# A change to a kernel

A Trainium2 kernel in Tile. Each change is traced through the code before it is run; then its result is given, and at the end why.

## The inputs

From the reference program:

~~~python
D_MODEL = 1024
BATCH = 1
SEQ = 256
DEPTH = 2
GRID_W = 64
CTX_LEN = 256
NORM_EPS = 1e-6
N_MOD = 6
RET_HEADS = 4
RET_DK = 128
RET_DV = 256
RET_QK = RET_HEADS * RET_DK
RET_V = RET_HEADS * RET_DV
RET_CHUNK = 128
ROPE_BASE = 10000.0
CONV_W = 512
CONV_K = 3
POOL_WINDOWS = (2, 4, 8, 16)
POOL_GROUPS = 4
POOL_GDIM = 128
POOL_W = POOL_GROUPS * POOL_GDIM
N_BRANCH = 3
IN_SPLITS = (RET_QK, RET_QK, RET_V, RET_V, CONV_W, CONV_W, CONV_W, POOL_W, N_BRANCH * D_MODEL)
IN_WIDTH = 2 * RET_QK + 2 * RET_V + 3 * CONV_W + POOL_W + N_BRANCH * D_MODEL
N_GROUPS = 4
EXP_PER_GROUP = 4
N_EXPERTS = N_GROUPS * EXP_PER_GROUP
TOP_K_INNER = 2
D_FF_EXPERT = 512
kernel_name = 'hybrid_retention_conv_pool_hmoe_dit'
_drawn_inputs = setup_inputs
def setup_inputs(seed: int = 0) -> dict:
    key = jax.random.key(seed)
    ks = jax.random.split(key, 26)
    f32 = jnp.float32
    def nrm(k, shape, scale):
        return jax.random.normal(k, shape, f32) * scale
    D = D_MODEL
    decay_base = jnp.log(2.0 ** jnp.arange(5, 5 + RET_HEADS, dtype=f32) - 1.0)
    return {
        'x': nrm(ks[0], (BATCH, SEQ, D), 1.0),
        'c': nrm(ks[1], (BATCH, D), 1.0),
        'ctx': nrm(ks[2], (BATCH, CTX_LEN, D), 1.0),
        'c_ctx': nrm(ks[3], (D,), 1.0),
        'w_ada': nrm(ks[4], (DEPTH, D, N_MOD * D), 0.5 * D ** -0.5),
        'b_ada': nrm(ks[5], (DEPTH, N_MOD * D), 0.02),
        'norm1': 1.0 + nrm(ks[6], (DEPTH, D), 0.05),
        'norm2': 1.0 + nrm(ks[7], (DEPTH, D), 0.05),
        'w_in': nrm(ks[8], (DEPTH, D, IN_WIDTH), D ** -0.5),
        'ret_decay': decay_base[None, None, :] + nrm(ks[9], (DEPTH, 2, RET_HEADS), 0.1),
        'conv_w': nrm(ks[10], (DEPTH, CONV_K, CONV_W), CONV_K ** -0.5),
        'pool_w': nrm(ks[11], (DEPTH, POOL_GROUPS, POOL_GDIM, POOL_GDIM), POOL_GDIM ** -0.5),
        'pool_scale': 1.0 + nrm(ks[12], (DEPTH, POOL_W), 0.1),
        'w_ret_out': nrm(ks[13], (DEPTH, RET_V, D), RET_V ** -0.5),
        'w_conv_out': nrm(ks[14], (DEPTH, CONV_W, D), CONV_W ** -0.5),
        'w_pool_out': nrm(ks[15], (DEPTH, POOL_W, D), POOL_W ** -0.5),
        'w_o': nrm(ks[16], (DEPTH, D, D), D ** -0.5),
        'w_rg': nrm(ks[17], (DEPTH, D, N_GROUPS), D ** -0.5),
        'b_rg': nrm(ks[18], (DEPTH, N_GROUPS), 0.01),
        'w_re': nrm(ks[19], (DEPTH, D, N_EXPERTS), D ** -0.5),
        'b_re': nrm(ks[20], (DEPTH, N_EXPERTS), 0.01),
        'w1': nrm(ks[21], (DEPTH, N_EXPERTS, D, D_FF_EXPERT), D ** -0.5),
        'w3': nrm(ks[22], (DEPTH, N_EXPERTS, D, D_FF_EXPERT), D ** -0.5),
        'w2': nrm(ks[23], (DEPTH, N_EXPERTS, D_FF_EXPERT, D), D_FF_EXPERT ** -0.5),
        'final_norm': 1.0 + nrm(ks[24], (D,), 0.05),
    }
def setup_inputs(seed=0):
    import zlib
    import numpy as np
    out = dict(_drawn_inputs(seed))
    spreads = {}
    factors = {'b_rg': 7.793, 'b_re': 23.523}
    for name, (base, spread) in spreads.items():
        noise = np.random.default_rng([zlib.crc32(name.encode()), seed]).standard_normal(out[name].shape)
        drawn = base * np.exp(spread * noise) if base else spread * noise
        out[name] = jnp.asarray(drawn.astype(out[name].dtype))
    for name, factor in factors.items():
        out[name] = (out[name] * factor).astype(out[name].dtype)
    return out
~~~

## The kernel

This version passes the check below. Parts that the changes do not touch are left out, as marked.

~~~python
import numpy as np
import concourse.bass as bass
import concourse.tile as tile
from concourse import mybir
F32 = mybir.dt.float32
F32R = mybir.dt.float32r
BF = mybir.dt.bfloat16
F16 = mybir.dt.float16
I32 = mybir.dt.int32
AF = mybir.ActivationFunctionType
OP = mybir.AluOpType
AX = mybir.AxisListType
PSUM = bass.MemoryType.PSUM
DRAM = bass.MemoryType.DRAM
P = 128
D = 1024
KD = D // P
S = 256
NL = 2
H = 4
FF = 512
NE = 16
EPS = 1e-6
RSCALE = float(np.float32(128.0) ** np.float32(-0.5))
WIN = (2, 4, 8, 16)
PIECES = 88
NOVF = (7, 7)
GROUPS = ((2,) * 8, (2,) * 4)
YB = (4, 2)
PRE = (2,2)
POP = (3, 3)
GTB = 5
RATE = (0.6,0.4)
RAW, SPL = 4, 4
RAWX = (10,10)
AHEAD = 1
RUN = 2
BUB = (range(22, 24), range(0))
TR = (range(20,24),range(0))
MIX = (range(8, 22), range(8, 20))
NOWSPLIT = ((), (0, 2), (0, 2), (0, 2))
V_BADA, V_N1, V_N2, V_PS, V_CW, V_BR, V_WR = 0, 96, 112, 128, 132, 144, 164
V_W = 324
C_ID, C_DC, C_FN, C_EX, C_OV, C_CV, C_SL, C_A = 0, 128, 144, 152, 168, 172, 188, 190
C_SW, C_IO, C_RC, C_RS, C_IC, C_W = 190, 318, 830, 1086, 1342, 1406
def split_tile(nc, pool, shape, src, tag, bufs):
    hi = pool.tile(shape, F32R, name=tag + "h", tag=tag + "h", bufs=bufs)
    lo = pool.tile(shape, F32R, name=tag + "l", tag=tag + "l", bufs=bufs)
    nc.scalar.copy(hi, src)
    nc.vector.tensor_sub(lo, src, hi.bitcast(F32))
    return hi, lo
def trunk(tc, io):
    nc = tc.nc
    es = []
    def pool(name, bufs=1, **kw):
        cm = tc.tile_pool(name=name, bufs=bufs, **kw)
        return cm, cm.__enter__()
    def close(cm):
        cm.__exit__(None, None, None)
    cm_c, cst = pool("const", side="right")
    cm_w, ring = pool("ring", side="right")
    cm_p, ps = pool("ps", space=PSUM)
    cm_d, dram = pool("scratch", space=DRAM)
    def mm_ps(shape, dt=F32):
        return ps.tile(shape, dt, name="mm", tag="mm", bufs=4)
    def st_ps(shape, dt=F32):
        return ps.tile(shape, dt, name="st", tag="st", bufs=2)
    def y_ps(shape, dt=F32):
        return ps.tile(shape, dt, name="yy", tag="yy", bufs=2)
    con = cst.tile([P, C_W], F32, name="con")
    vec = cst.tile([P, NL, V_W], F32, name="vec")
    pw = cst.tile([P, NL, 4, P], F32, name="pw")
    nc.sync.dma_start(con[:, :C_A], io["con"][:, :C_A])
    cv = con[:, C_CV:C_CV + 16].rearrange("p (k v) -> p k v", v=2)
    tri = cst.tile([P, 2, P], BF, name="tri")
    ident = con[:, C_ID:C_ID + P]
    swap = con[:, C_SW:C_SW + P]
    iota = con[:, C_IO:C_IO + P]
    iotan = con[:, C_IO:C_IO + 2 * S]
    ropec = con[:, C_RC:C_RC + S]
    ropes = con[:, C_RS:C_RS + S]
    invc = con[:, C_IC:C_IC + 64].rearrange("p (g c) -> p g c", g=4)
    tokid = cst.tile([P, 4], F32, name="tokid")
    def late_consts():
        nc.sync.dma_start(con[:, C_A:], io["con"][:, C_A:])
        nc.sync.dma_start(pw, io["pw"])
        nc.gpsimd.iota(tokid, pattern=[[P, 4]], base=0, channel_multiplier=1,
                       allow_small_or_imprecise_dtypes=True)
        nc.vector.tensor_scalar(tri[:, 0], iota, tokid[:, 0:1], None, op0=OP.is_gt)
        nc.vector.memset(tri[:, 1], 1.0)
    ones = cst.tile([P, 1], F32, name="ones")
    nc.vector.memset(ones, 1.0)
    neghalf = cst.tile([P, 4], F32, name="neghalf")
    nc.vector.memset(neghalf, -0.5)
    mods = [cst.tile([P, 6 * KD, 2], F32, name=f"mod{l}") for l in range(NL)]
    sc_a = [[cst.tile([P, KD, 2], F32, name=f"sca{l}{i}") for i in range(2)] for l in range(NL)]
    sv = cst.tile([P, KD, 2], F32, name="sv")
    se = cst.tile([P, KD, 2], F32, name="se")
    nc.scalar.activation(se, cv, AF.Exp, scale=-1.0)
    nc.vector.tensor_scalar(se, se, 1.0, None, op0=OP.add)
    nc.vector.reciprocal(se, se)
    nc.vector.tensor_mul(sv, cv, se)
    svr = cst.tile([P, KD, 4], F32R, name="svr")
    nc.vector.tensor_copy(svr[:, :, 0:2], sv)
    nc.vector.tensor_sub(svr[:, :, 2:4], sv, svr[:, :, 0:2].bitcast(F32))
    more = []
    turns = [0]
    def load(src):
        t = None
        if more:
            xp, n = more[-1]
            if turns[0] % (RAW + n) < n:
                t = xp.tile([P, D], F32, name="rawx", tag="rawx", bufs=n)
            turns[0] += 1
        if t is None:
            t = ring.tile([P, D], F32, name="raw", tag="raw", bufs=RAW)
        nc.sync.dma_start(t, src)
        return t
    ahead = []
    def wsplit(src):
        return split_tile(nc, ring, [P, D], ahead.pop(0) if ahead else load(src), "w", SPL)
    def mm3(out, st, mv, start, stop):
        nc.tensor.matmul(out, st[0], mv[0], start=start, stop=False)
        nc.tensor.matmul(out, st[0], mv[1], start=False, stop=False)
        nc.tensor.matmul(out, st[1], mv[0], start=False, stop=stop)
    def ada_now(g, tmp):
        n4 = 4 if NOWSPLIT[g] else 2
        p_ = mm_ps([n4, 512])
        for i in range(4):
            src = io["wada0"][g, i]
            if i in NOWSPLIT[g]:
                ops = [(svr, 4, a) for a in wsplit(src)]
            else:
                ops = [(sv, 2, load(src))]
            for k in range(2):
                kk = 2 * i + k
                for st, m, w in ops:
                    nc.tensor.matmul(p_[0:m], st[:, kk], w[:, k * 512:k * 512 + 512], start=kk == 0 and w is ops[0][2],
                                     stop=kk == KD - 1 and w is ops[-1][2], skip_group_check=True)
        r = tmp.tile([4, 512], F32, name="arow", tag="arow", bufs=2)
        nc.scalar.copy(r[0:n4], p_)
        q = st_ps([P, 4, 2])
        for c in range(4):
            nc.tensor.matmul(q[:, c], r[0:n4, c * P:(c + 1) * P], con[0:n4, C_SL:C_SL + 2], start=True, stop=True)
        n = 4 * g
        nc.vector.tensor_add(mods[0][:, n:n + 4], q, vec[:, 0, V_BADA + 2 * n:V_BADA + 2 * n + 8].rearrange(
            "p (c v) -> p c v", v=2))
    part = {}
    dones = []
    def ada(l, i):
        g, hf = divmod(i, 2)
        w = load(io["wada"][l * 48 - 16 + i]).rearrange("p (k n) -> p k n", k=4)
        if hf == 0:
            part[l] = [cst.tile([P, 256], F32, name=f"acc{v}", tag=f"acc{v}", bufs=2) for v in range(2)]
        acc = part[l]
        for v in range(2):
            for k in range(4):
                s = sv[:, 4 * hf + k, v:v + 1]
                if hf == 0 and k == 0:
                    nc.vector.tensor_scalar(acc[v], w[:, k], s, None, op0=OP.mult)
                else:
                    nc.vector.scalar_tensor_tensor(acc[v], w[:, k], s, acc[v], op0=OP.mult, op1=OP.add)
        if hf == 1:
            def done():
                q = st_ps([P, 2, 2])
                for c in range(2):
                    for v in range(2):
                        nc.tensor.matmul(q[:, c, v:v + 1], acc[v][:, c * P:(c + 1) * P], ones,
                                         start=True, stop=True)
                n = 2 * g
                nc.vector.tensor_add(mods[l][:, n:n + 2], q,
                                     vec[:, l, V_BADA + 2 * n:V_BADA + 2 * n + 4].rearrange(
                                         "p (c v) -> p c v", v=2))
            dones.append(done)
    def ada_pe(l, g, tmp):
        w = [load(io["wada"][l * 48 - 16 + 2 * g + hf]).rearrange("p (k n) -> p k n", k=4) for hf in range(2)]
        def go():
            p_ = mm_ps([2, 256])
            for k in range(KD):
                nc.tensor.matmul(p_, sv[:, k], w[k // 4][:, k % 4], start=k == 0, stop=k == KD - 1)
            r = tmp.tile([2, 256], F32, name="prow", tag="prow", bufs=2)
            nc.scalar.copy(r, p_)
            q = st_ps([P, 2, 2])
            for c in range(2):
                nc.tensor.transpose(q[:, c], r[:, c * P:(c + 1) * P], ident[0:2, 0:2])
            n = 2 * g
            nc.vector.tensor_add(mods[l][:, n:n + 2], q, vec[:, l, V_BADA + 2 * n:V_BADA + 2 * n + 4].rearrange(
                "p (c v) -> p c v", v=2))
        return go
    def ada_scale(l, i):
        v0 = (V_N1, V_N2)[i]
        nc.vector.scalar_tensor_tensor(
            sc_a[l][i], mods[l][:, (3 * i + 1) * KD:(3 * i + 2) * KD], 1.0,
            vec[:, l, v0:v0 + 16].rearrange("p (k v) -> p k v", v=2), op0=OP.add, op1=OP.mult)
    queue = []
    credit = [0.0]
    def fill(n):
        while dones:
            dones.pop(0)()
        credit[0] += n
        while credit[0] >= 1.0:
            credit[0] -= 1.0
            if queue:
                queue.pop(0)()
    def fill_all():
        while queue or dones:
            fill(1)
    def q_ada(l, groups):
        for g in groups:
            for i in range(2):
                queue.append(lambda i=2 * g + i: ada(l, i))
            if g in (7, 19):
                queue.append(lambda i=g // 12: (fill(0), ada_scale(l, i)))
    ND = 2 * S - 1
    dg = dram.tile([NL * H, 2, ND], F32, name="dg")
    dw = dram.tile([NL * H, 2, P * ND], F32, name="dw")
    def decays(tp):
        q = NL * H
        rd = con[0:q, C_DC:C_DC + 2]
        t0 = tp.tile([q, 2], F32, name="t0")
        t1 = tp.tile([q, 2], F32, name="t1")
        lg = tp.tile([q, 2], F32, name="lg")
        nc.vector.tensor_scalar(t0, rd, -1.0, None, op0=OP.mult)
        nc.vector.tensor_tensor(t0, t0, rd, op=OP.min)
        nc.scalar.activation(t1, t0, AF.Exp)
        nc.scalar.activation(t1, t1, AF.Ln, bias=1.0)
        nc.vector.tensor_scalar(t0, rd, 0.0, None, op0=OP.min)
        nc.vector.tensor_sub(lg, t0, t1)
        dl = tp.tile([q, 3, ND], F32, name="dl")
        nc.gpsimd.iota(dl[:, 0], pattern=[[1, ND]], base=1 - S, channel_multiplier=0,
                       allow_small_or_imprecise_dtypes=True)
        nc.gpsimd.tensor_scalar(dl[:, 1], dl[:, 0], 0.0, None, op0=OP.is_ge)
        nc.gpsimd.tensor_scalar(dl[:, 2], dl[:, 0], 0.0, None, op0=OP.is_le)
        ev = [tp.tile([q, 2, ND], F32, name=f"ev{i}") for i in range(2)]
        for i, sg in enumerate((1.0, -1.0)):
            nc.gpsimd.tensor_scalar(ev[i][:, 0], dl[:, 0], sg, 0.0, op0=OP.mult, op1=OP.max)
            nc.gpsimd.tensor_scalar(ev[i][:, 1], dl[:, 0], sg, float(S), op0=OP.mult, op1=OP.add)
            nc.scalar.activation(ev[i], ev[i], AF.Exp, scale=lg[:, i:i + 1])
            nc.gpsimd.tensor_tensor(ev[i][:, 0], ev[i][:, 0], dl[:, 1 + i], op=OP.mult)
        nc.gpsimd.tensor_tensor(ev[0], ev[0], ev[1], op=OP.add)
        nc.gpsimd.tensor_scalar(ev[0], ev[0], RSCALE, 0.0, op0=OP.mult, op1=OP.add)
        nc.gpsimd.dma_start(dg, ev[0])
    def spread(l, h):
        i = l * H + h
        with tc.issue_after(normed[0].ins):
            nc.scalar.dma_start(dw[i].rearrange("m (p j) -> p m j", j=ND),
                                dg[i].unsqueeze(0).to_broadcast([P, 2, ND]))
    def table(tab, l, h):
        src = dw[l * H + h, :, P - 1:P - 1 + P * (ND - 1)].rearrange("m (p j) -> p m j", j=ND - 1)
        nc.scalar.dma_start(tab, src[:, :, 0:3 * P])
    class Rms:
        def __init__(self, tmp, n):
            self.tmp, self.n, self.nt = tmp, n, n // P
            self.acc = tmp.tile([P, n], F32, name="sqa", tag="sqa", bufs=1)
        def add(self, k, x):
            if k == 0:
                nc.scalar.activation(self.acc, x, AF.Square)
                return
            sq = self.tmp.tile([P, self.n], F32, name="sq", tag="sq", bufs=2)
            nc.scalar.activation(sq, x, AF.Square)
            nc.vector.tensor_add(self.acc, self.acc, sq)
        def total(self):
            p_ = y_ps([P, 4])
            for t in range(self.nt):
                nc.tensor.matmul(p_[:, t:t + 1], self.acc[:, t * P:(t + 1) * P], ones, start=True, stop=True)
            return p_
        def column(self):
            tmp, nt = self.tmp, self.nt
            p_ = self.total()
            ms = tmp.tile([P, 4], F32, name="ms", tag="ms", bufs=1)
            nc.vector.tensor_scalar(ms[:, :nt], p_[:, :nt], 1.0 / D, EPS, op0=OP.mult, op1=OP.add)
            r = tmp.tile([P, 4], F32, name="rs", tag="rs", bufs=1)
            nc.gpsimd.tensor_tensor(r[:, :nt], ms[:, :nt], neghalf[:, :nt], op=OP.pow)
            return r
        def finish(self):
            r = self.column()
            b = st_ps([P, self.n])
            for t in range(self.nt):
                nc.tensor.transpose(b[:, t * P:(t + 1) * P], r[:, t:t + 1].to_broadcast([P, P]), ident)
            return b
    class RmsP(Rms):
        def __init__(self, tmp, work, n):
            self.tmp, self.work, self.n, self.nt = tmp, work, n, n // P
            self.acc = tmp.tile([P, 4], F32, name="sqc", tag="sqc", bufs=1)
        def add(self, k, x):
# ... lines 286 to 288 left out
            sq = self.work.tile([P, self.n], F32, name="sq", tag="sq", bufs=3)
# ... lines 290 to 294 left out
            def sums(s=self.s, k=k):
                for t in range(self.nt):
                    nc.tensor.matmul(self.p[:, t:t + 1], s[:, t * P:(t + 1) * P], ones, start=k < RUN and t == 0,
                                     stop=k == KD - 1 and t == self.nt - 1, skip_group_check=True)
# ... lines 299 to 303 left out
        def total(self):
            return self.acc
    def rstd(tmp, x, n):
        r = Rms(tmp, n)
        for k in range(KD):
            r.add(k, x[:, k])
        return r.finish()
    normed = [None]
    def mix_norm(l, tmp, hT, x, b):
        for s, n in ((0, 2),) if l < NL - 1 else ((1, 1), (0, 1)):
            for k in range(KD):
                c = slice(s * S, (s + n) * S)
                h = tmp.tile([P, n * S], F32, name="hf", tag="hf", bufs=4)
# ... lines 317 to 328 left out
    def mixers(l, xsrc, x):
        last = l == NL - 1
        N = S if last else 2 * S
# ... lines 332 to 336 left out
        def nextw(k=KD):
            while len(ready) <= AHEAD:
                i = next(piece, None)
                if i is None:
                    break
                ready.append(wsplit(io["wmix"][l, i]))
            h, lo = ready.pop(0)
            return (h.rearrange("p (k n) -> p k n", k=k), lo.rearrange("p (k n) -> p k n", k=k))
        def proj(w, act, k0, nk, lo, n, ko=0):
            p_ = mm_ps([P, n])
            for k in range(nk):
                mm3(p_, (w[0][:, k0 + k], w[1][:, k0 + k]),
                    (act[0][:, ko + k, lo:lo + n], act[1][:, ko + k, lo:lo + n]), k == 0, k == nk - 1)
            return p_
        cm_a, mixa = pool(f"mixa{l}")
        hT = [mixa.tile([P, KD, 2 * S], F32R, name=f"hT{i}") for i in range(2)]
# ... lines 353 to 356 left out
        yr = [mixb.tile([P, KD, N], F32R, name=f"yr{i}") for i in range(2)]
        yc = [mixb.tile([P, 4, N], F32R, name=f"yc{i}") for i in range(2)]
        yp = [mixb.tile([P, 4, N], F32R, name=f"yp{i}") for i in range(2)]
# ... lines 360 to 362 left out
        def unit(f, *a):
            r = f(*a)
            pos[0] += 1
            for g in side.pop(pos[0], []):
                g()
            fill(RATE[l])
            return r
        def after(d, f):
            side.setdefault(pos[0] + 1 + d, []).append(f)
        def u_qk(h, i, qk):
            lo, n = (off, N) if i == 0 else (0, 2 * S)
            p_ = proj(nextw(), hT, 0, KD, lo, n)
            o = hd.tile([P, n], F32, name="qk", tag=f"qk{i}", bufs=1)
            raw = hd.tile([P, S], F32, name="qr", tag="qr", bufs=2)
# ... lines 377 to 380 left out
            def rope():
                sw = st_ps([P, S])
                nc.tensor.matmul(sw, swap, raw, start=True, stop=True)
                t = hd.tile([P, S], F32, name="rt", tag="rt", bufs=2)
                nc.vector.tensor_mul(t, raw, ropec)
                nc.vector.tensor_mul(o[:, n - S:], sw, ropes)
                nc.vector.tensor_add(o[:, n - S:], o[:, n - S:], t)
            after(1, rope)
        def u_v(t2, wv, v):
            p_ = mm_ps([P, 2, 2 * P])
            for t in range(2):
                for k in range(KD):
                    c = slice((2 * t2 + t) * P, (2 * t2 + t + 1) * P)
                    mm3(p_[:, t], (hT[0][:, k, c], hT[1][:, k, c]),
                        (wv[k // 4][0][:, k % 4], wv[k // 4][1][:, k % 4]), k == 0, k == KD - 1)
            nc.scalar.copy(v[:, 2 * t2:2 * t2 + 2], p_)
        def u_g(e, sg):
            p_ = proj(nextw(), hT, 0, KD, off, N)
            s = hd.tile([P, N], F32, name="sg", tag=f"sg{e}", bufs=2 if last else 1)
            nc.scalar.activation(s, p_, AF.Sigmoid)
            nc.vector.tensor_mul(s, s, p_)
            sg.append(s)
        def scores(tab, qk, pr):
            q, k_ = qk
            for j in range(4):
# ... lines 406 to 408 left out
                a = hd.tile([P, n], F32, name="pr", tag=f"pr{j}", bufs=1)
# ... lines 410 to 416 left out
        def attend(h, pr, v, sg):
            yn = hd.tile([P, nt, 2 * P], F32, name="yn", tag="yn", bufs=1)
            st = hd.tile([P, nt, 6], F32, name="bs", tag="bs", bufs=2)
            mv = hd.tile([P, nt, 2], F32, name="mv", tag="mv", bufs=2)
# ... lines 421 to 433 left out
            ve = hd.tile([P, 2, nt], F32, name="ve", tag="ve", bufs=2)
# ... lines 435 to 439 left out
            def turn():
                for e in range(2):
                    p_ = st_ps([P, N])
                    for t in range(nt):
                        nc.tensor.transpose(p_[:, t * P:(t + 1) * P], yn[:, t, e * P:(e + 1) * P], ident)
                    f = hd.tile([P, N], F32, name="yf", tag="f", bufs=2)
                    nc.vector.tensor_mul(f, p_, sg[e])
                    c = 2 * h + e
                    nc.scalar.copy(yr[0][:, c], f)
                    nc.vector.tensor_sub(yr[1][:, c], f, yr[0][:, c].bitcast(F32))
            after(2, turn)
        for h in range(H):
            tab = hd.tile([P, 2, 384], F32, name="tab", tag="tab", bufs=1)
# ... lines 453 to 465 left out
            v = hd.tile([P, 4, 2 * P], F32, name="v", tag="v", bufs=1)
# ... lines 467 to 478 left out
        def u_conv(j, i, c):
            p_ = proj(nextw(), hT, 0, KD, off, N)
            if i == 0:
                cs = hd.tile([P, nst, S], F32, name="cs", tag="cs", bufs=1)
                nc.scalar.copy(cs.rearrange("p a c -> p (a c)"), p_)
                c.append(cs)
            elif i == 1:
                u = hd.tile([P, nst, S + 2], F32, name="u", tag="u", bufs=1)
# ... lines 487 to 494 left out
            else:
                f = hd.tile([P, N], F32, name="f", tag="f", bufs=2)
# ... lines 497 to 499 left out
        def u_pool(j):
            win = WIN[j]
            W = S + 16
            pu = proj(nextw(), hT, 0, KD, off, N)
            b = [hd.tile([P, nst, W], F32, name=f"b{i}", tag=f"b{i}", bufs=1) for i in range(3 if win > 2 else 2)]
# ... lines 505 to 515 left out
            f = hd.tile([P, nst, S], F32, name="pf", tag="f", bufs=2)
# ... lines 517 to 521 left out
            def mix():
                p_ = st_ps([P, N])
                nc.tensor.matmul(p_, pw[:, l, j],
                                 f.rearrange("p a c -> p (a c)"), start=True, stop=True)
                sc = vec[:, l, V_PS + j:V_PS + j + 1]
                nc.scalar.activation(yp[0][:, j], p_, AF.Copy, scale=sc)
                nc.vector.scalar_tensor_tensor(yp[1][:, j], p_, sc, yp[0][:, j].bitcast(F32),
                                               op0=OP.mult, op1=OP.subtract)
# ... lines 530 to 541 left out
        mT = [mp.tile([P, KD, N], F32R, name=f"mT{i}") for i in range(2)]
        cm_h, gp = pool(f"gate{l}")
        for n in range(KD):
            acc = None
            for br in range(3):
                p_ = proj(nextw(), hT, 0, KD, off, N)
                s = gp.tile([P, N], F32, name="sig", tag=f"sig{br}", bufs=1)
                nc.scalar.activation(s, p_, AF.Sigmoid)
                fill(RATE[l])
                if br == 0:
                    o_ = proj(nextw(), yr, 0, KD, 0, N)
# ... lines 553 to 557 left out
                if br == 1:
                    fill(RATE[l])
                nc.vector.tensor_mul(s, s, o_)
                if acc is not None:
# ... lines 562 to 568 left out
        if x is None:
# ... lines 570 to 572 left out
            x["t"] = xp.tile([P, KD, 2 * S], F32, name="xT")
# ... lines 574 to 581 left out
        aw = tmp.tile([P, nst, KD, 20], F32, name="aw")
        brow = tmp.tile([P, nst, D], F32, name="brow")
        lb = tmp.tile([P, nst, 20], F32, name="lb")
# ... lines 585 to 601 left out
        xs = tmp.tile([P, nt, D], F32, name="xs")
        def chunk(n):
# ... lines 604 to 609 left out
            xa = tmp.tile([P, N], F32, name="xa", tag="xa", bufs=2)
# ... lines 611 to 622 left out
        for n in range(KD):
            p_ = proj(nextw(), mT, 0, KD, 0, N)
            more.append((rx, RAWX[l]))
            while len(early) < min(RAWX[l], PRE[l] * (n + 1)):
                early.append(load(io["wmoe"][(l,) + order[len(early)]]))
            more.pop()
# ... lines 629 to 637 left out
        x["ada"] = [ada_pe(l, g, mo) for g in BUB[l]]
        more.append((rx, RAWX[l]))
        ahead.extend(early)
        x.update(rms=rms, lp=lp, lb=lb, xs=xs, brow=brow)
# ... lines 642 to 644 left out
    def members(l, u):
        return [u, u + NE // 2] if l == NL - 1 else [u]
    def experts(l):
        return [e for u in range(NE // len(members(l, 0))) for e in members(l, u)]
    def moe(l, xd):
        xt = xd["t"]
        last = l == NL - 1
        N = S if last else 2 * S
# ... lines 653 to 655 left out
        NM = len(members(l, 0))
        NU = NE // NM
        x = xt[:, :, off:]
        mo, tmp, gx = xd["mo"], xd["tmp"], xd["gx"]
        h2d = dram.tile([N, D], F32, name=f"h2d{l}")
        exc = [mo.tile([P, nt, NE], F32, name=f"exc{j}") for j in range(2)]
        tw = [mo.tile([P, nt, 3], F32, name=f"tw{j}") for j in range(2)]
        rj = [mo.tile([P, nt], F32, name=f"rj{j}") for j in range(2)]
        cnt = mo.tile([P, NE], F32, name="cnt")
        slot = mo.tile([P, 3, NU], F32, name="slot")
        idx = mo.tile([P, NU], I32, name="idx")
        wsl = mo.tile([P, NU], F32, name="wsl")
        capt = [mo.tile([P, nt], F32, name=f"capt{j}") for j in range(2)]
        own_ = mo.tile([P, 2, NU], F32, name="own_")
        cap = mo.tile([P, NE], F32, name="cap")
        ovs = mo.tile([P, 8, 3], F32, name="ovs")
        tbl = mo.tile([1, 8], I32, name="tbl")
        r_ = xd["rms"].column()
        lg_ = tmp.tile([P, nt, 20], F32, name="lgt")
# ... lines 675 to 683 left out
        def tt(shape, name):
            return tmp.tile(shape, F32, name=name)
        prio = con[:, C_OV:C_OV + 4]
        def first_max(src, name):
            m = tt([P, nt], name + "m")
            nc.vector.tensor_reduce(m, src, axis=AX.X, op=OP.max)
            o = tt([P, nt, 4], name + "o")
            nc.vector.tensor_tensor(o, src, m.unsqueeze(2).to_broadcast([P, nt, 4]), op=OP.is_equal)
            nc.vector.tensor_tensor(o, o, prio.unsqueeze(1).to_broadcast([P, nt, 4]), op=OP.mult)
            f = tt([P, nt], name + "f")
            nc.vector.tensor_reduce(f, o, axis=AX.X, op=OP.max)
            nc.vector.tensor_tensor(o, o, f.unsqueeze(2).to_broadcast([P, nt, 4]), op=OP.is_equal)
            return m, o
# ... lines 697 to 707 left out
        mb = tmp.tile([P, nt, NE], BF, name="mb")
# ... lines 709 to 718 left out
        def of_choice(out, j, v):
            r = tmp.tile([P, nt, NE], F32, name="rr", tag="rr", bufs=2)
            nc.vector.tensor_tensor(r, v, exc[j], op=OP.mult)
            nc.vector.tensor_reduce(out, r, axis=AX.X, op=OP.add)
# ... lines 723 to 726 left out
        if NM == 2:
            lim = tmp.tile([P, NE], F32, name="lim")
            pos = tmp.tile([P, nt, NE], F32, name="pos")
            fits = tmp.tile([P, nt, NE], F32, name="fits")
# ... lines 731 to 737 left out
            pj = [tmp.tile([P, nt], F32, name=f"pj{j}") for j in range(2)]
# ... lines 739 to 741 left out
        def places(pl, num, r):
            sl = [pl.tile([P, nt, P], F32R, name=f"sl{j}") for j in range(2)]
            for j in range(2):
                for t in range(nt):
                    nc.vector.tensor_scalar(sl[j][:, t], num, r[j][:, t:t + 1], None, op0=OP.is_equal)
            return sl
        def slots(sl, movs, n):
            p_ = y_ps([P, n])
            terms = [(j, t, m) for m in movs for j in range(2) for t in range(nt)]
            for i, (j, t, m) in enumerate(terms):
                nc.tensor.matmul(p_, sl[j][:, t], m(j, t), start=i == 0, stop=i == len(terms) - 1)
            return p_
        def main_slots(sl, i):
            return slots(sl, [lambda j, t, m=m: mov[j][:, t, i, m * NU:m * NU + NU] for m in range(NM)], NU)
        mov = [tmp.tile([P, nt, 3, NE], F32R, name=f"mov{j}") for j in range(2)]
        def fill_mov(i):
            for j in range(2):
                nc.vector.tensor_tensor(mov[j][:, :, i], exc[j], tw[j][:, :, i:i + 1].to_broadcast([P, nt, NE]),
                                        op=OP.mult)
# ... lines 761 to 780 left out
        for j, w in enumerate((w1, w2)):
            hi = tmp.tile([P, nt], F32R, name="wh", tag="wh", bufs=2)
# ... lines 783 to 791 left out
        if NM == 2:
# ... lines 793 to 796 left out
            used = tmp.tile([P, NU], F32, name="used")
# ... lines 798 to 804 left out
        def gather(ix, xf):
            g = gx.tile([P, D], F32, name="g", tag="g", bufs=1)
            nc.gpsimd.indirect_dma_start(out=g, out_offset=None, in_=h2d,
                                         in_offset=bass.IndirectOffsetOnAxis(ap=ix, axis=0))
            X = [gx.tile([P, KD, P], F32R, name=f"X{i}", tag=f"X{i}", bufs=2) for i in range(2)]
            def turn_x():
                for f2 in range(2):
                    p_ = st_ps([P, 4, P])
                    for f in range(4):
                        nc.tensor.transpose(p_[:, f], g[:, (4 * f2 + f) * P:(4 * f2 + f + 1) * P], ident)
                    c = slice(4 * f2, 4 * f2 + 4)
                    nc.scalar.copy(X[0][:, c], p_)
                    nc.vector.tensor_sub(X[1][:, c], p_, X[0][:, c].bitcast(F32))
            GT = gx.tile([P, N], F32R, name="GT", tag="GT", bufs=GTB)
            nc.gpsimd.tensor_scalar(GT, iotan[:, :N], xf, None, op0=OP.is_equal)
            return X, GT, turn_x
        def hidden(src, m, X):
            p_ = mm_ps([P, FF])
            for q in range(4):
                w = wsplit(src(4 * m + q))
                w = [a.rearrange("p (k n) -> p k n", k=2) for a in w]
                for k in range(2):
                    kk = 2 * q + k
                    mm3(p_, (X[0][:, kk], X[1][:, kk]), (w[0][:, k], w[1][:, k]), kk == 0, kk == KD - 1)
                step()
            return p_
        def gated(h1, h3, mine=None):
            a = ex_.tile([P, FF], F32, name="a", tag="a", bufs=1)
            nc.scalar.activation(a, h1, AF.Silu)
            if mine is None:
                nc.vector.tensor_mul(a, a, h3)
            else:
                nc.vector.scalar_tensor_tensor(a, a, mine, h3, op0=OP.mult, op1=OP.mult)
            return a
        def turn(a):
            p_ = st_ps([P, 4, P])
            for f in range(4):
                nc.tensor.transpose(p_[:, f], a[:, f * P:(f + 1) * P], ident)
            return split_tile(nc, ex_, [P, 4, P], p_, "aT", 1)
        def down(yp_, src, aT, ws, first=True, final=True, halves=False):
            if final:
                y = [ex_.tile([P, D], F32R, name=f"y{i}", tag=f"y{i}", bufs=YB[l]) for i in range(2)]
            def out(n):
                c = slice(n * 512, n * 512 + 512)
                nc.scalar.activation(y[0][:, c], yp_[n], AF.Copy, scale=ws)
                nc.vector.scalar_tensor_tensor(y[1][:, c], yp_[n], ws, y[0][:, c].bitcast(F32),
                                               op0=OP.mult, op1=OP.subtract)
            def piece(f, w, n):
                c = slice(n * 512, n * 512 + 512)
                mm3(yp_[n], (aT[0][:, f], aT[1][:, f]), (w[0][:, c], w[1][:, c]), first and f == 0, final and f == 3)
# ... lines 855 to 889 left out
        def step():
            calls[0] += 1
            if between and (calls[0] % POP[l] == 0 or calls[0] > 12 * (NE - 1)):
                between.pop(0)()
        def overflow_table():
            e16 = con[:, C_EX:C_EX + 16]
            over = [ex_.tile([P, nt], F32, name=f"over{j}") for j in range(2)]
# ... lines 897 to 905 left out
            nq = ex_.tile([P, 3, NE], F32, name="nq")
            for q in range(3):
                nc.vector.tensor_scalar(nq[:, q], cnt, float(P * q), None, op0=OP.is_gt)
            no = ex_.tile([P, NE], F32, name="no")
            nc.vector.tensor_add(no, nq[:, 0], nq[:, 1])
            nc.vector.tensor_add(no, no, nq[:, 2])
            run = [ex_.tile([P, NE], F32, name=f"run{i}") for i in range(2)]
# ... lines 913 to 918 left out
            base = ex_.tile([P, NE], F32, name="base")
            nc.vector.tensor_sub(base, run[i], no)
            bio = iota[:, :8].unsqueeze(2).to_broadcast([P, 8, NE])
            own = ex_.tile([P, 8, NE], F32, name="own")
            own2 = ex_.tile([P, 8, NE], F32, name="own2")
# ... lines 924 to 927 left out
            eb = ex_.tile([P, 8], F32, name="eb")
# ... lines 929 to 932 left out
            for j in range(2):
                q = ex_.tile([P, 3, nt], F32, name=f"oq{j}")
                for i in range(3):
                    nc.vector.tensor_scalar(q[:, i], over[j], P * i - 0.5, None, op0=OP.is_gt)
                qs = ex_.tile([P, nt], F32, name=f"oqs{j}")
                nc.vector.tensor_add(qs, q[:, 0], q[:, 1])
                nc.vector.tensor_add(qs, qs, q[:, 2])
                r = ex_.tile([P, nt], F32, name=f"or{j}")
# ... lines 941 to 943 left out
                eb_ = ex_.tile([P, nt, NE], F32, name="eb_", tag="eb_", bufs=1)
                nc.vector.tensor_tensor(eb_, exc[j], base.unsqueeze(1).to_broadcast([P, nt, NE]), op=OP.mult)
                b = ex_.tile([P, nt], F32, name="ob", tag="ob", bufs=2)
# ... lines 947 to 950 left out
                ob = ex_.tile([P, nt, 8], F32, name="ohb", tag="ohb", bufs=2)
                nc.vector.tensor_tensor(ob, iota[:, :8].unsqueeze(1).to_broadcast([P, nt, 8]),
                                        b.unsqueeze(2).to_broadcast([P, nt, 8]), op=OP.is_equal)
                m_ = ex_.tile([P, nt, 8, 3], F32R, name=f"om{j}")
# ... lines 955 to 960 left out
        def block(u):
            return gather(idx[:, u:u + 1], slot[:, 0, u:u + 1])
        def source(e):
            return lambda i: io["wmoe"][l, e, i]
# ... lines 965 to 972 left out
        for i, (u, m, e) in enumerate(seq):
# ... lines 974 to 994 left out
            if i == 1:
                overflow_table()
        go = [] if last else [ada_pe(1, g, mo) for g in TR[0]]
        after = RmsP(xd["fin"], ex_, N)
        for f_ in scatter(group, after):
# ... lines 1000 to 1003 left out
        with tc.For_i(0, r) as it:
            ev = nc.sync.value_load(tbl[:, bass.ds(it + 1, 1)], min_val=0, max_val=NE - 1)
            cur = ex_.tile([P, 3], F32, name="cur", tag="cur", bufs=1)
            nc.vector.tensor_copy(cur, ovs[:, bass.ds(it, 1)].rearrange("p a c -> p (a c)"))
            ci = ex_.tile([P, 1], I32, name="ci", tag="ci", bufs=1)
            nc.vector.tensor_copy(ci, cur[:, 0:1])
            cw = ex_.tile([P, 1], F32, name="cw", tag="cw", bufs=1)
# ... lines 1011 to 1024 left out
    def src0(tmp, hT):
        x = tmp.tile([P, KD, 2 * S], F32, name="x0")
        nc.sync.dma_start(vec, io["vec"])
        decays(tmp)
        more.append((tmp, RAWX[0]))
        ada_now(0, tmp)
        nc.sync.dma_start(x, io["xT"])
# ... lines 1032 to 1039 left out
        mix_norm(0, tmp, hT, x, None)
        q_ada(0, MIX[0])
        q_ada(1, range(8))
    x = mixers(0, src0, None)
    rms1 = moe(0, x)
    def src1(tmp, hT):
        more.append((tmp, 8))
        go = [ada_pe(1, g, tmp) for g in TR[1]]
        more.pop()
        mix_norm(1, tmp, hT, x["t"], rms1.finish())
        for f in go:
            f()
        q_ada(1, MIX[1])
    mixers(1, src1, x)
    rms2 = moe(1, x)
# ... lines 1055 to 1057 left out
    for k4 in range(0, KD, 4):
        o = tmp.tile([P, 4, S], F32, name="o", tag="o", bufs=2)
# ... lines 1060 to 1067 left out
def _cols(v):
    return np.swapaxes(v.reshape(v.shape[:-1] + (-1, P)), -1, -2)
def _fm(w):
    k, n = w.shape[-2:]
    w = w.reshape(w.shape[:-2] + (k // P, P, n // P, P))
    m = w.ndim
    w = np.transpose(w, tuple(range(m - 4)) + (m - 2, m - 3, m - 4, m - 1))
    return w.reshape(w.shape[:-2] + (k,))
def _layout(i):
# ... lines 1077 to 1086 left out
    def two(v):
        return np.repeat(np.transpose(_cols(v), (1, 0, 2)), 2, axis=-1)
# ... lines 1089 to 1125 left out
    col = np.tile(np.arange(64, dtype=f), rows)
# ... lines 1127 to 1137 left out
    con[0:4, C_SL:C_SL + 2] = np.tile(np.eye(2, dtype=f), (2, 1))
# ... lines 1139 to 1143 left out
def kernel(**inputs):
# ... lines 1145 to 1148 left out
    for name, v in _layout(inputs).items():
        arrays[f"in_{name}_dram"] = v
        io[name] = nc.dram_tensor(f"in_{name}_dram", v.shape, mybir.dt.from_np(v.dtype), kind="ExternalInput").ap()
    io["out"] = nc.dram_tensor("out_0_dram", (P, KD, S), F32, kind="ExternalOutput").ap()
# ... lines 1153 to 1158 left out
~~~

## The check

Each version is built for the chip and then run in the instruction-level simulator with its race detector on. The run must end, and the outputs must be finite and agree with the reference within bounds. A version can fail by a data race, a semaphore race, a deadlock, NaN or inf, wrong values, a read of memory that it has not written, or a refusal by the build. The simulator fills memory that was never written with NaN and refuses most reads of bytes that still belong to an earlier tile. Tile gives a tile its slot at its first write; tiles of one tag take their slots in the order in which the code first writes them, while other ready work may be reordered; a deadlock over slots is found when the kernel is built.

## Change 1, to the kernel above

~~~diff
--- before.py
+++ after.py
@@ -32,12 +32,12 @@
 GTB = 5
 RATE = (0.6,0.4)
 RAW, SPL = 4, 4
-RAWX = (10,10)
+RAWX = (10, 12)
 AHEAD = 1
 RUN = 2
 BUB = (range(22, 24), range(0))
-TR = (range(20,24),range(0))
-MIX = (range(8, 22), range(8, 20))
+TR = (range(20,24),range(8,10))
+MIX = (range(8, 22), range(12,20))
 NOWSPLIT = ((), (0, 2), (0, 2), (0, 2))
 V_BADA, V_N1, V_N2, V_PS, V_CW, V_BR, V_WR = 0, 96, 112, 128, 132, 144, 164
 V_W = 324
~~~

### Trace

1. The diff, hunk by hunk.
- `RAWX[1]` 10 to 12: `bufs` of tag `rawx` in pool `rx` for layer 1, the bound on `early`, and the modulus `RAW + n` in `load`.
- `TR[1]` empty to `range(8,10)`: `src1` now calls `ada_pe(1, g, tmp)` for g = 8, 9. This touches `raw` in `ring` or `rawx` in `tmp`, `prow` in `tmp`, PSUM tags `mm` and `st`, and `mods[1]`.
- `MIX[1]` `range(8,20)` to `range(12,20)`: `q_ada(1, MIX[1])` no longer queues groups 8 to 11.

2. Which columns of `mods[1]` does each group write? `mods` is `[P, 6 * KD, 2]`, so 48 columns. Both `ada` and `ada_pe` set `n = 2 * g` and write `mods[l][:, n:n + 2]`, giving 24 groups. Before the change, layer 1 had `q_ada(1, range(8))` for columns 0 to 15, `MIX[1]` for 16 to 39, and `ada_pe(1, g, mo) for g in TR[0]` for 40 to 47. `BUB[1]` is `range(0)`. That is 8 + 12 + 4 = 24 groups, matching the tile.

3. After the change: groups 0 to 7 (columns 0 to 15), 8 and 9 (16 to 19), 12 to 19 (24 to 39), 20 to 23 (40 to 47). That is 8 + 2 + 8 + 4 = 22 groups. Does anything else write groups 10 and 11? `ada_now` writes `mods[0]` only, `BUB[1]` is still empty and `TR[0]` is unchanged. Columns 20 to 23 of `mods[1]` have no writer. The tile has no tag shared with another and no memset, so those bytes hold the NaN fill.

4. Are columns 20 to 23 read? `ada_scale` reads `(3 * i + 1) * KD:(3 * i + 2) * KD`, which is 8:16 and 32:40. Both ranges are written, and the `g in (7, 19)` hook survives because 19 is still in `range(12,20)`. These place the six blocks of 8: shift 0:8, scale 8:16, third block 16:24, shift 24:32, scale 32:40, sixth block 40:48. With `N_MOD = 6` the third block is the mixer's gate, one column per chunk n, at 16 + n. The lines that read it (in 629 to 637) are left out. The printed loop `for n in range(KD): p_ = proj(nextw(), mT, ...)` runs n = 0 to 7. Chunks 0 to 3 need columns 16 to 19, now from `ada_pe`. Chunks 4 to 7 need columns 20 to 23, whose weights `io["wada"][52:56]` are never loaded (48 - 16 + 20 = 52). A correct layer-1 output cannot be formed without them.

5. The new `ada_pe` calls, indices. g = 8 loads `wada` 32 + 16 + hf = 48, 49; g = 9 loads 50, 51. `ada(1, i)` used i = 16 to 19 for the same four pieces, so they are in range. The view `k=4` gives `[P, 4, 256]`, and `w[k // 4][:, k % 4]` covers k = 0 to 7.

6. Operands. The matmul has fp32 `sv[:, k]` of `[128, 2]` stationary and 256 moving columns, into `mm_ps([2, 256])`: 1 KiB, inside one bank, `start=k == 0`. ScalarE copies PSUM to `r` in SBUF. The fp32 transposes write `q[:, c]` in `st_ps`, each overwriting its own columns. `tensor_add` has one PSUM input, the most that the Trainium skill page "PSUM — Partial Sum Buffer" allows VectorE. `sv`, `ident` and `vec` are all written in the prologue or `src0`.

7. Slots in `src1`. `more.append((tmp, 8))` makes the test `turns[0] % 12 < 8`. Four loads are held until `go` runs after `mix_norm`. Four consecutive turns give at most 4 tiles to `raw` (`RAW = 4`) or 4 to `rawx` (8 slots). Can a held tile block a load that `go` needs? `go()` loads nothing, and it needs only `mm`, `prow` and `st` slots, which their readers free. The bodies of `mix_norm` and the caller of `src1` are left out, so any prefetch between is not traced; the printed lines form no cycle.

8. `RAWX[1] = 12`. `early` grows to `min(12, 2 * (n + 1))`: 2, 4, ..., 12 at n = 5, then stays. The rule `turns % 16 < 12` sends at most 12 of these to `rawx` (12 slots) and at most 4 to `raw`. Tiles parked in `raw` are read only in `moe`. If all four `raw` slots were parked while `nextw` still loads through `ring`, the build would deadlock. Before the change, 10 turns modulo 14 came under the same rule; where the loads land depends on `turns[0]`, which unseen lines set, so it stays open.

9. Space. `rx` grows by 2 × 4096 bytes per partition, and `tmp` in `src1` gains up to 8 × 4096 plus 2 × 1024 for `prow`. In layer 1, N = 256 halves `yr`, `yc`, `yp` and `mT`, and layer 0 already holds 10 `rawx` slots in its `tmp`. The total cannot be formed from the printed pools.

10. Weighing. The missing writes of steps 3 and 4 hold on every schedule. A build refusal for space or a slot deadlock would come earlier, but both are only possible. The bytes of columns 20 to 23 sit in the `const` pool under a tile allotted once, so they carry the NaN fill rather than an earlier tile's data. The forecast is that chunk 4 of the layer-1 mixer output takes a NaN gate, and NaN spreads through the residual to the output. A refused read of unwritten memory ranks second.

Verdict before the run: it produces NaN or inf (chance of passing: 3 in 100).

### Result

The version read memory that it had not written, or went out of bounds.

~~~text
RuntimeError: Attempt to read data for sbuf tensor mod1_77 (id: 14) accessed memory that's uninitialized
~~~

## Trying a fix

Steps 3 and 4 found it: `mod1_77` is layer 1's `mods[1]`, whose columns 20 to 23 have no writer. `MIX[1]` starting at 12 set it off. Groups 10 and 11 must return; queueing them avoids four more held loads in `src1`.

~~~diff
--- before.py
+++ after.py
@@ -38,5 +38,5 @@
 BUB = (range(22, 24), range(0))
 TR = (range(20,24),range(8,10))
-MIX = (range(8, 22), range(12,20))
+MIX = (range(8, 22), range(10,20))
 NOWSPLIT = ((), (0, 2), (0, 2), (0, 2))
 V_BADA, V_N1, V_N2, V_PS, V_CW, V_BR, V_WR = 0, 96, 112, 128, 132, 144, 164
~~~

Groups 0 to 7, 8 to 9, 10 to 19 and 20 to 23 now make 24, so each column of `mods[1]` has one writer. The queue holds 20 pieces, against 24 in the passing kernel, and still ends at group 19, whose hook calls `ada_scale`. The failing version was built and ran, so its pools fitted; no pool grows. The remaining risk is four more loads through `raw` shifting slot turns, which looks small. Chance of passing: 90 in 100.

The patched version passed the check.

The run confirms the cure: the layer-1 ranges again cover all 24 groups, and the check passes (the patched version was not run on a chip). No order is added beyond the two queued groups' own work. It takes back only the removal of groups 10 and 11 from the queue; groups 8 and 9 still move to `TR[1]`, as in change 1. `RAWX` and `TR` were not tested alone. For layer 0, `MIX[0]` and `BUB[0]` cover groups 8 to 23 without a gap; of the calls that write its first 16 columns only `ada_now(0, tmp)` is printed.

## Why change 1 failed

The rule comes from the code and the simulator: each column of the layer-1 modulation tile needs a writer before it is read, because here a read of its unwritten bytes stopped the run. Before the change `MIX[1] = range(8, 20)` supplied the groups between `range(8)` and `TR[0]`.

A chip would be harmed too (not run): weights 52 to 55 are never loaded, so four modulation columns would hold leftover SBUF bytes.

The trace in hindsight. The forecast of failure and its cause held, but not its form: the run stopped at the refused read that step 10 ranked second. Step 3 decided the case with its count of 22 groups out of 24.

Step 10 is false in "takes a NaN gate, and NaN spreads through the residual to the output": the simulator refused the read of `mod1_77` itself.

Step 4 inferred the reader from left-out lines, and the message confirms only the tile. Steps 7 to 9 also rested on left-out lines. The error came at run time, so the build found no slot deadlock and no lack of space. The patched version keeps `RAWX = (10, 12)` and `TR[1] = range(8,10)`.

To carry over. When work items move between range constants such as `MIX`, `TR` and `BUB`, list the union of all ranges that fill one layer's tile, literal ones included (here `range(8)` and `TR[0]` fill the tile of layer 1), and match it against the columns of that tile. In this simulator a read of a gap in an SBUF tile stopped the run as an uninitialized read rather than showing up as NaN.
